# A change to a kernel

A Trainium2 kernel in raw Bass. Each change is traced through the code before it is run; then its result is given, and at the end why.

## The inputs

From the reference program:

~~~python
D_MODEL = 1024
BATCH = 1
SEQ = 512
DEPTH = 2
CHUNK = 64
N_META = 16
EPS = 1e-6
NEG_INF = -1e30
FFN_RESIDUAL = 0.5
D_FF = 2816
D_CONV = 512
CONV_WIDTH = 3
D_SSM = 512
SSM_GROUP = 16
SSM_GROUPS = D_SSM // SSM_GROUP
SSM_STATE = 64
DT_MIN = 0.001
DT_MAX = 0.1
D_IN_EVEN = 3 * D_CONV + D_SSM
D_MIX_EVEN = D_CONV + D_SSM
N_HEADS = 16
N_KV_HEADS = 4
Q_PER_KV = N_HEADS // N_KV_HEADS
HEAD_DIM = 64
D_QKV = (N_HEADS + 2 * N_KV_HEADS) * HEAD_DIM
WINDOW = 128
WINDOW_CHUNKS = WINDOW // CHUNK
N_EVEN = (DEPTH + 1) // 2
N_ODD = DEPTH // 2
kernel_name = 'hybrid_conv_s5_swa_macaron_trunk'
~~~

The reference program's inputs, by name, type and shape:

~~~text
x: float32 [1, 512, 1024]
meta_tokens: float32 [16, 1024]
norm_ff1: float32 [2, 1024]
ff1_w_gate: float32 [2, 1024, 2816]
ff1_w_up: float32 [2, 1024, 2816]
ff1_w_down: float32 [2, 2816, 1024]
norm_mix: float32 [2, 1024]
even_w_in: float32 [1, 1024, 2048]
conv_w: float32 [1, 3, 512]
ssm_lambda_re: float32 [1, 32, 64]
ssm_lambda_im: float32 [1, 32, 64]
ssm_log_step: float32 [1, 32]
ssm_b_re: float32 [1, 32, 64, 16]
ssm_b_im: float32 [1, 32, 64, 16]
ssm_c_re: float32 [1, 32, 16, 64]
ssm_c_im: float32 [1, 32, 16, 64]
ssm_d: float32 [1, 512]
glu_w: float32 [1, 512, 512]
glu_b: float32 [1, 512]
even_w_out: float32 [1, 1024, 1024]
attn_w_qkv: float32 [1, 1024, 1536]
attn_q_norm: float32 [1, 64]
attn_k_norm: float32 [1, 64]
attn_sinks: float32 [1, 16]
attn_w_o: float32 [1, 1024, 1024]
norm_ff2: float32 [2, 1024]
ff2_w_gate: float32 [2, 1024, 2816]
ff2_w_up: float32 [2, 1024, 2816]
ff2_w_down: float32 [2, 2816, 1024]
~~~

## The kernel

This version passes the check below. Parts that the changes do not touch are left out, as marked.

~~~python
import math
from contextlib import ExitStack
import concourse.bass as bass
from concourse import mybir
F32 = mybir.dt.float32
F32R = mybir.dt.float32r
I32 = mybir.dt.int32
ALU = mybir.AluOpType
ACT = mybir.ActivationFunctionType
AX_X = mybir.AxisListType.X
P = 128
ARENA = 11300
BLK = 16
UNITW = BLK * P
def trunk_program(nc, a, out, stop=None):
# ... lines 16 to 29 left out
    NT = SEQ // P
    NH = a["attn_sinks"].shape[1]
    HD = a["attn_q_norm"].shape[1]
    NKV = (a["attn_w_qkv"].shape[2] // HD - NH) // 2
    QP = NH // NKV
# ... lines 35 to 38 left out
    NB = NT * NKV
# ... lines 40 to 43 left out
    FF = [(0, 0)]
# ... lines 45 to 49 left out
    ATT = (FF[2][0] + FU, FF[2][1] + FJ)
    WO = (ATT[0] + 2 + NKV, ATT[1] + 2 * NKV)
    FF.append((WO[0] + KD // 2, WO[1] + KD))
# ... lines 53 to 62 left out
    with ExitStack() as ctx:
# ... lines 64 to 72 left out
        raw = sb("raw", [P, 2, UNITW])
# ... lines 74 to 132 left out
        (q_hat, k_all, va, vs, vm, bias, s_all, pn_m, p_w, p_m, stat, toks, keyn, rq, nq, sink_t, dist) = carve(
            [2 * 2 * SEQ, NKV * KROW, NT * 256, NT * 256, NKV * 2 * P, 2 * 2 * 2 * KEYS, 2 * 4 * KEYS, 2 * P, 512, P, 2 * 3 * 4, 6 * 8, 3 * 20, 2 * 16, 3 * 16, NH, P + META])
        q_hat = q_hat.rearrange("p (b c t n) -> p b c t n", b=2, c=NC, t=2)
        k_all = k_all.rearrange("p (g n) -> p g n", g=NKV)
        va = va.rearrange("p (j n) -> p j n", j=NT)
        vs = vs.rearrange("p (j n) -> p j n", j=NT)
        vm = vm.rearrange("p (g c n) -> p g c n", g=NKV, c=2)
# ... lines 140 to 147 left out
        w3h, w3l = act_h[:, NT * 2:NT * 3, 0:512], act_l[:, NT * 2:NT * 3, 0:512]
        raw_landed = [sem("raw_landed0"), sem("raw_landed1")]
        wh_ready, wl_ready = sem("wh_ready"), sem("wl_ready")
        tile_full, tile_evac = sem("tile_full"), sem("tile_evac")
# ... lines 152 to 208 left out
        def _(pool):
# ... lines 210 to 226 left out
            pool.wait_ge(raw_landed[0], 32)
# ... lines 228 to 256 left out
            def exp_of(o, x):
# ... lines 258 to 274 left out
                tt(S(K2), S(KF), S(K1), ALU.subtract)
# ... lines 276 to 310 left out
            tt(S(T2), S(T2), S(T1), ALU.subtract)
# ... lines 312 to 318 left out
            tt(S(CS), S(T0), S(T1), ALU.subtract)
# ... lines 320 to 337 left out
            tt(S(T1), S(T1), S(T2), ALU.subtract)
# ... lines 339 to 341 left out
            def cmul(o_r, o_i, x_r, x_i, y_r, y_i, t0, t1, t2, t3):
# ... lines 343 to 346 left out
                tt(o_r, t0, t1, ALU.subtract)
# ... lines 348 to 363 left out
            tt(v3(bb4), v3(bb4), tmp5, ALU.subtract)
# ... lines 365 to 369 left out
            for hf in range(KC // 2):
# ... lines 371 to 384 left out
                while k < NCH - 1:
# ... lines 386 to 392 left out
                    tt(cv[:, :, k + 1:k + 1 + n], ta, tb, ALU.subtract)
# ... lines 394 to 408 left out
            def table(ft, x_a, row_a, x_b, row_b, lo, n, at):
# ... lines 410 to 420 left out
                tt(buf, buf, ptmp[:, 0:w], ALU.subtract)
# ... lines 422 to 477 left out
            tt(d0[:, 0:P], d1, d0[:, 0:P], ALU.subtract)
# ... lines 479 to 518 left out
            for g_ in range(2, NKV):
# ... lines 520 to 524 left out
        def _(sp):
            def load_unit(c, i, sources):
                wait(sp, wl_ready, c - 1 + 2 * i)
                for src, b0, nk in sources:
                    m = src.shape[2]
                    sp.dma_start(raw[:, c % 2, b0 * P:b0 * P + nk * m].rearrange("p (k m) -> p k m", k=nk), src).then_inc(raw_landed[c % 2], 16)
# ... lines 531 to 572 left out
            kv = slice(NH * HD, (NH + 2 * NKV) * HD)
            for n in range(2):
                load_unit(ATT[0] + n, 0, [(w_qkv[:, 4 * n + 2 * m:4 * n + 2 * m + 2, kv], 2 * m * 4, 2) for m in range(2)])
            with sp.Fori(0, NKV // 2) as i:
# ... lines 577 to 579 left out
            with sp.Fori(0, KD // 4) as i:
                for s in range(2):
                    two_column_tiles(w_o, WO[0], s, i)
# ... lines 583 to 593 left out
        def _(pe):
# ... lines 595 to 612 left out
            def x_job(u, j, pair, slot, blocks, col, m=None, new_unit=True):
                if new_unit:
                    pe.wait_ge(wl_ready, u + 1)
                wait(pe, tile_evac, j - 1)
# ... lines 617 to 621 left out
            def output_tile(d):
                pe.wait_ge(tile_evac, FF[3][1] + FJ - KD + d + 1)
# ... lines 624 to 638 left out
            def ffn(n, col):
                m = FFNORM[n]
                u0, j0 = FF[n]
                done = 0
                for part, nf in enumerate(PART):
                    def gate_up(i, m=None):
                        for s in range(2):
                            u, j = u0 + s + 2 * i, j0 + 2 * s + 4 * i
                            if m == 0 and s == 0:
                                first_job(col)
                                first_scale()
                                pe.wait_ge(wl_ready, 1)
# ... lines 651 to 661 left out
                    j0 += 2 * nf
                    done += nf
                    def down(i):
                        for s in range(2):
                            pe.wait_ge(wl_ready, u0 + s + 2 * i + 1)
                            pe.wait_ge(tile_evac, j0 + s + 2 * i - 1)
# ... lines 668 to 680 left out
                    j0 += KD
# ... lines 682 to 713 left out
            def u_chunks(i):
                pe.wait_ge(tile_evac, MIX[1] + in_at["u", i] + 1)
# ... lines 716 to 768 left out
            for p in range(4 * KC):
                stages(2 * p)
                if p % 2 == 0:
                    pe.wait_ge(wl_ready, MIX[0] + p // 2 + 1)
                pe.wait_ge(tile_evac, MIX[1] + p - 1)
# ... lines 774 to 789 left out
            pe.wait_ge(wl_ready, GLU[0] + 1)
# ... lines 791 to 799 left out
            for j in range(2):
                pe.wait_ge(tile_evac, GLU[1] + j - 1)
# ... lines 802 to 805 left out
            for j in range(2, KC):
                pe.wait_ge(tile_evac, GLU[1] + j - 1)
                glu_blocks(j, 0, KC).then_inc(tile_full, 1)
            for d in range(KD):
                if d % 2 == 0:
                    pe.wait_ge(wl_ready, WOUT[0] + d // 2 + 1)
                pe.wait_ge(tile_evac, WOUT[1] + d - 1)
# ... lines 813 to 826 left out
            u0, j0 = ATT
            KVW = 2 * NKV * HD
# ... lines 829 to 844 left out
            pe.wait_ge(wl_ready, u0 + 1)
# ... lines 846 to 850 left out
            pe.wait_ge(wl_ready, u0 + 2)
            for tile_at in token_tiles:
                key_value(1, *tile_at).then_inc(kv_full, 1)
            def query_part(g, t, half, sums=None):
                slot = (u0 + g) % 2
                if half == 0:
                    if t == 0:
                        pe.wait_ge(wl_ready, u0 + 2 + g + 1)
                    if g:
                        pe.wait_ge(tile_evac, j0 + 2 * g + t - 1)
                        if t == 1:
                            pe.wait_ge(hn_var, g)
                c0, width, _ = REAL
                for k in range(half * KD // 2, (half + 1) * KD // 2):
                    b = t * KD + k
                    for q, (w, x) in enumerate(((wh, xh), (wh, xl), (wl, xh))):
                        last = nc.tensor.matmul(ps[:, 2 + t, :], w[:, slot, b * P:(b + 1) * P], x[:, k, c0:c0 + width],
                                                start=(k == 0 and q == 0), stop=(k == KD - 1 and q == 2))
                    if sums is not None:
                        at = 2 * (k - half * KD // 2)
                        query_sums(sums, at, at + 2)
                if half:
                    last.then_inc(tile_full, 1)
            def query_sums(g, c0=0, c1=NC):
                if c0 == 0:
                    pe.wait_ge(hn_sq, 2 * g + 2)
                    pe.wait_ge(tile_evac, j0 + 2 * g + 2)
                for c in range(c0, c1):
                    last = nc.tensor.matmul(ps[:, 3, 2 * c:2 * c + 2], q_squares[:, c * P:(c + 1) * P], pair_ones[:, 0:P:HD], start=True, stop=True)
                if c1 == NC:
                    last.then_inc(hn_sum, 1)
            def keys_t():
                pe.wait_ge(key_ready, NT + 1)
                for b in range(2):
                    nc.tensor.transpose(ps[:, 1, b * META:(b + 1) * META], r[0:META, b * P:(b + 1) * P], ident[0:META, 0:META])
                    for t in range(NT):
                        at = t % 2 * 256 + b * P
                        last = nc.tensor.transpose(ps[:, 6 + b, t * P:(t + 1) * P], (t_a, t_c)[t // 2][:, at:at + P], ident[:])
                    last.then_inc(kt_full, 1)
            def scores(n):
                g, j = divmod(n, NT)
                if j == 0:
                    pe.wait_ge(qn_step, QSTEPS * (g + 1))
                    pe.wait_ge(kt_act, g // 2 + 1)
                    pe.wait_ge(kt_dve, 1 + (g + 1) // 2)
                wait(pe, s_evac, n)
                for c in range(2):
                    at = (2 * j + c) * CH
                    for hh in range(2):
                        rows = slice(hh * HD, (hh + 1) * HD)
                        q_in = q_hat[rows, g % 2, 2 * j + c, :, :].rearrange("p t n -> p (t n)")
                        o = ps[:, 4 + hh, c * KEYS:(c + 1) * KEYS]
                        nc.tensor.matmul(o[:, 0:P], q_in, k_all[rows, g, at:at + P], start=True, stop=True)
                        last = nc.tensor.matmul(o[:, P:KEYS], q_in, k_all[rows, g, CH + SEQ:CH + SEQ + META + 1], start=True, stop=True)
                last.then_inc(s_full, 1)
            def probs_t(n):
                pe.wait_ge(pn_ready, n + 1)
                wait(pe, pw_evac, n)
                wait(pe, pm_evac, n)
                for k in range(4):
                    nc.tensor.transpose(ps[:, 6, k * P:(k + 1) * P], (t_a, t_c)[n % 2][:, k * P:(k + 1) * P], ident[:])
                nc.tensor.transpose(ps[:, 7, 0:P], pn_m[:, n % 2, :], ident[:]).then_inc(pt_full, 1)
            def values(n):
                g, j = divmod(n, NT)
                pe.wait_ge(pm_evac, n + 1)
                pe.wait_ge(pw_evac, n + 1)
                wait(pe, ol_done, n - 1)
                for c, x in enumerate((vs, va)):
                    o = ps[:, n % 2, c * P:(c + 1) * P]
                    nc.tensor.matmul(o, vm[:, g, c, :], p_m, start=True, stop=False)
                    for hh in range(2):
                        last = nc.tensor.matmul(o[hh * HD:(hh + 1) * HD], x[:, j, g * HD:(g + 1) * HD], p_w[:, (2 * c + hh) * P:(2 * c + hh + 1) * P], start=False, stop=True)
                last.then_inc(o_full, 1)
            for t in range(2):
                for half in range(2):
                    query_part(0, t, half)
            keys_t()
            query_sums(0)
            query_part(1, 0, 0)
            query_part(1, 0, 1)
            scores(0)
            query_part(1, 1, 0)
            scores(1)
            query_part(1, 1, 1)
            def out_part(d, k0, k1, sums=None):
                c0, width, _ = REAL
# ... lines 937 to 943 stand in the diff
                        pe.wait_ge(s_evac, NB)
                pe.wait_ge(ol_done, NT * ((k1 + 1) // 2))
                for k in range(k0, k1):
                    b = d % 2 * KD + k
                    for q, (w, x) in enumerate(((wh, act_h), (wh, act_l), (wl, act_h))):
                        last = nc.tensor.matmul(ps[:, 2 + d, :], w[:, (WO[0] + d // 2) % 2, b * P:(b + 1) * P], x[:, k, c0:c0 + width],
                                                start=(k == 0 and q == 0), stop=(k == KD - 1 and q == 2))
                    if sums is not None:
                        query_sums(sums, NT * (k - k0), NT * (k - k0 + 1))
                return last
            fill = {8: [(0, 0, 2)], 9: [(0, 2, 4)], 10: [(1, 0, 1)], 11: [(1, 1, 2)], 12: [(1, 2, 4)], 13: [(0, 4, 6)], 14: [(2, 0, 4)], 15: [(1, 4, 6), (2, 4, 6)]}
            for n in range(NB):
                g, j = divmod(n, NT)
                probs_t(n)
                if n + 2 < NB:
                    scores(n + 2)
                sums = g + 1 if j == 0 and g + 1 < NKV else None
                if g + 2 < NKV:
                    query_part(g + 2, j // 2, j % 2, sums)
                for d, k0, k1 in fill.get(n, ()):
                    out_part(d, k0, k1, sums)
                values(n)
            out_part(3, 0, 6)
            for d in range(4):
                out_part(d, KD - 2, KD).then_inc(tile_full, 1)
            for d in range(4, KD):
                c0, width, _ = REAL
                if d % 2 == 0:
                    pe.wait_ge(wl_ready, WO[0] + d // 2 + 1)
                if d >= 6:
                    pe.wait_ge(tile_evac, WO[1] + d - 5)
                for k in range(KD):
                    b = d % 2 * KD + k
                    block = lambda w, w3: w3[:, b // 4, b % 4 * P:(b % 4 + 1) * P] if d < 6 else w[:, (WO[0] + d // 2) % 2, b * P:(b + 1) * P]
                    for q, (w, x) in enumerate(((block(wh, w3h), act_h), (block(wh, w3h), act_l), (block(wl, w3l), act_h))):
                        last = nc.tensor.matmul(ps[:, d - 4, :], w, x[:, k, c0:c0 + width], start=(k == 0 and q == 0), stop=(k == KD - 1 and q == 2))
                last.then_inc(tile_full, 1)
            ffn(3, REAL)
        @block.scalar
        def _(act):
            def split_high(c, i, jobs):
                act.wait_ge(raw_landed[c % 2], 32 * (c // 2 + 1) + 32 * i)
                wait(act, tile_full, jobs)
                nc.scalar.activation(wh[:, c % 2, :], raw[:, c % 2, :], ACT.Copy).then_inc(wh_ready, 1)
            def norm_input(m, d, col, evacuated):
                cols = span(col)
                act.wait_ge(*evacuated)
                nc.scalar.activation(sq[:, cols], h[:, d, cols], ACT.Square).then_inc(sq_done, 1)
                scaled_high(m, d, col)
            def scaled_high(m, d, col):
                cols = span(col)
                nc.scalar.activation(xh[:, d, cols], h[:, d, cols], ACT.Copy,
                                     scale=vec[:, GAIN[m] + d:GAIN[m] + d + 1] if isinstance(d, int) else vec[:, bass.ds(d + GAIN[m], 1)]).then_inc(xh_done, 1)
            def root_mean(m, col):
                cols = span(col)
                act.wait_ge(var_ready, scaled(m))
                nc.scalar.activation(sq[:, cols], sq[:, cols], ACT.Sqrt).then_inc(sd_ready, 1)
            def output_tile(d):
                act.wait_ge(fin_full, d + 1)
                nc.scalar.activation(arena[:, d * SEQ:(d + 1) * SEQ], ps[:, 4 + d % 4, :], ACT.Copy).then_inc(fin_evac, 1)
            def ffn(n, col):
                m = FFNORM[n]
                u0, j0 = FF[n]
                cols = span(col)
                done = 0
                for part, nf in enumerate(PART):
                    def gate_up(i, first=False):
                        for s in range(2):
                            j, k = j0 + 2 * s + 4 * i, done + s + 2 * i
                            split_high(u0 + s + 1, i, j)
                            if first and s == 0 and n:
                                root_mean(m, col)
                            act.wait_ge(tile_evac, j + 1)
                            nc.scalar.activation(t_b[:, cols], t_a[:, cols], ACT.Silu).then_inc(silu_done[n], 1)
                            act.wait_ge(gated[n], k + 1)
                            nc.scalar.activation(act_h[:, s + 2 * i, cols], t_c[:, cols], ACT.Copy).then_inc(act_h_done[n], 1)
                    gate_up(0, part == 0)
                    with act.Fori(1, nf // 2) as i:
                        gate_up(i)
                    u0 += nf
                    j0 += 2 * nf
                    done += nf
                    def down(i, last=False):
                        for s in range(2):
                            if not (last and s == 1):
                                split_high(u0 + s + 1, i, j0 + s + 2 * i)
                            if part == 1 and n == 3 and 2 * i + s:
                                output_tile(2 * i + s - 1)
                            if part == 1 and n < 3:
                                norm_input(m + 1, s + 2 * i, col, (tile_evac, j0 + s + 2 * i + 1))
# ... lines 1034 to 1041 left out
                    j0 += KD
# ... lines 1043 to 1058 left out
            act.wait_ge(raw_landed[0], 32)
            GW = KD * P
            nc.scalar.activation(wh[:, 0, 0:GW], raw[:, 0, 0:GW], ACT.Copy).then_inc(gate_split[0], 1)
# ... lines 1062 to 1065 left out
            for d in range(KD):
                scaled_high(0, d, ALL)
                if d == KD // 2:
                    nc.scalar.activation(wh[:, 0, GW:2 * GW], raw[:, 0, GW:2 * GW], ACT.Copy).then_inc(wh_ready, 1)
            act.wait_ge(tok_r, 2)
            for t in range(NT):
                nc.scalar.activation(t_c[:, t * P:(t + 1) * P], ident[:], ACT.Copy, scale=tok[:, 1, t:t + 1]).then_inc(r_diag, 1)
            nc.scalar.activation(t_b[0:META, 0:META], ident[0:META, 0:META], ACT.Copy, scale=tok[0:META, 1, NT:NT + 1]).then_inc(r_diag, 1)
# ... lines 1074 to 1078 left out
            def chunks_evac(i):
                act.wait_ge(yf, YN[f"u{i}"])
                nc.scalar.activation(uc4[0:NCH].rearrange("c g (t h) -> c t g h", t=T),
                                     Y[0:NCH, :].rearrange("c (t g h) -> c t g h", t=T, g=GT), ACT.Copy).then_inc(ye, 1)
            def tables_evac(i):
                act.wait_ge(xf, XN[f"l{i}"])
                nc.scalar.activation(blt, X, ACT.Copy).then_inc(xe, 1)
# ... lines 1086 to 1089 left out
            def y_high(i):
                act.wait_ge(yf, YN[f"y{i}"])
                nc.scalar.activation(act_h[:, 2 * KC + i, :].rearrange("p (c b t) -> p b t c", b=2, t=4),
                                     ps[:, 6:8, 0:4 * NCH].rearrange("p b (t c) -> p b t c", t=4), ACT.Copy).then_inc(yth_done, 1)
            def conv_high(i):
                act.wait_ge(dve_mix, 5 * i + 5)
                nc.scalar.activation(act_h[:, i, :], t_a[:], ACT.Copy).then_inc(yah_done, 1)
# ... lines 1097 to 1120 left out
            conv_high(2)
            split_mix(8)
            gelu(3)
            y_high(3)
            conv_high(3)
            split_high(WOUT[0], 0, GLU[1])
            for k in range(KC):
                act.wait_ge(tile_full, GLU[1] + k + 1)
                nc.scalar.activation(halves(t_b, ALL), banks(2 * (k % 2), ALL), ACT.Sigmoid,
                                     bias=vec[:, V_GLUB + k:V_GLUB + k + 1]).then_inc(tile_evac, 1)
                act.wait_ge(yb_prod, k + 1)
                nc.scalar.activation(act_h[:, KC + k, :], t_a[:], ACT.Copy).then_inc(ybh_done, 1)
            def project(u0, j0, col, m):
                with act.Fori(0, KD // 4) as i:
                    for s in range(2):
                        split_high(u0 + s + 1, i, j0 + 2 * s + 4 * i)
                        for n in range(2):
                            norm_input(m, 2 * s + n + 4 * i, col, (tile_evac, j0 + 2 * s + n + 4 * i + 1))
            project(*WOUT, ALL, 2)
            ffn(1, ALL)
            ffn(2, ALL)
            u0, j0 = ATT
            split_high(u0 + 1, 0, j0)
            act.wait_ge(kv_half, 1)
            split_high(u0 + 2, 0, 0)
            KW = NKV * HD
            for n, (bank, width) in enumerate(((4, META), (5, P), (6, P), (7, P), (0, P))):
                act.wait_ge(kv_full, n + 1)
                wait(act, key_sum, n - 1)
                nc.scalar.activation(t_b[0:width, n % 2 * KW:(n % 2 + 1) * KW], ps[0:width, bank, 0:KW], ACT.Square).then_inc(key_sq, 1)
                if n == 0:
                    act.wait_ge(tok_ready, 1)
                    for c in range(4):
                        rows = slice(c * 32, c * 32 + META)
                        last = nc.scalar.activation(vm[rows, :, c // 2, c % 2 * HD:(c % 2 + 1) * HD], ps[0:META, bank, KW:2 * KW].rearrange("p (g n) -> p g n", g=NKV),
                                                    ACT.Copy, scale=toks[0:META, 0, 0:1])
                else:
                    for out_v, rows in windows(None, n - 1):
                        last = nc.scalar.activation(out_v, ps[rows, bank, KW:2 * KW], ACT.Copy, scale=toks[rows, 0, n:n + 1])
                last.then_inc(value_evac, 1)
            split_high(u0 + 3, 0, 0)
            def query_tile(g, t):
                act.wait_ge(tile_full, j0 + 2 * g + t + 1)
                wait(act, hn_sum, g)
                if g == 0:
                    act.wait_ge(key_ready, NT + 1)
                by_chunk = lambda x: x.rearrange("p (c n) -> p c n", c=NC)
                nc.scalar.activation(q_squares.rearrange("p (c t n) -> p c t n", c=NC, t=2)[:, :, t, :], by_chunk(ps[:, 2 + t, :]), ACT.Square).then_inc(hn_sq, 1)
                if g >= 2:
                    act.wait_ge(s_full, NT * (g - 1))
                nc.scalar.activation(q_hat[:, g % 2, :, t, :], by_chunk(ps[:, 2 + t, :]), ACT.Copy, scale=vec[:, V_QN:V_QN + 1]).then_inc(tile_evac, 1)
            def key_tile(g):
                act.wait_ge(kt_full, g // 2 + 1)
                for half in range(2):
                    last = nc.scalar.activation(k_all[half * HD:(half + 1) * HD, g, CH:CH + SEQ], ps[0:HD, 6 + g // 2, :], ACT.Copy, scale=vec[0:HD, V_KN:V_KN + 1])
                last.then_inc(kt_act, 1)
            def exps(n):
                st = stat[:, n % 2]
                act.wait_ge(nm_ready, n + 1)
                for k in range(4):
                    p = s_all[:, n % 2, k, 0:KEYS]
                    last = nc.scalar.activation(p, p, ACT.Exp, bias=st[:, 0, k:k + 1], accum_out=st[:, 1, k:k + 1])
                last.then_inc(es_ready, 1)
            def probs(n):
                act.wait_ge(pt_full, n + 1)
                nc.scalar.activation(p_w, ps[:, 6, :], ACT.Copy).then_inc(pw_evac, 1)
            def out_high(n):
                g, j = divmod(n, NT)
                act.wait_ge(o_full, n + 1)
                nc.scalar.activation(act_h[:, 2 * g:2 * g + 2, META + j * P:META + (j + 1) * P].rearrange("p t (c n) -> p t c n", c=2),
                                     ps[:, n % 2, 0:2 * P].rearrange("p (c t n) -> p t c n", c=2, t=2), ACT.Copy).then_inc(oh_done, 1)
            for t in range(2):
                query_tile(0, t)
            key_tile(0)
            split_high(u0 + 4, 0, j0 + 2)
            key_tile(2)
            query_tile(1, 0)
            exps(0)
            query_tile(1, 1)
            exps(1)
# ... lines 1201 to 1217 stand in the diff
                norm_input(5, d, REAL, (tile_evac, WO[1] + d + 1))
            ffn(3, REAL)
            act.wait_ge(fin_full, KD)
            last = (KD - 1) * SEQ
            nc.scalar.activation(arena[:, last + SEQ // 2:last + SEQ], ps[:, 4, SEQ // 2:SEQ], ACT.Copy).then_inc(fin_half[1], 1)
        @block.vector
        def _(dve):
            v = nc.vector
            def split_low(c, i):
                dve.wait_ge(wh_ready, c + 2 * i + 1)
                v.tensor_tensor(wl[:, c % 2, :], raw[:, c % 2, :], wh[:, c % 2, :].bitcast(F32), ALU.subtract).then_inc(wl_ready, 1)
            def tile(pair, col):
                return banks(2 * pair, col)
            def clear_sums(m):
                v.memset(ssq[:], 0.0).then_inc(ssq_step, 1)
            def norm_input(m, d, col):
                cols = span(col)
                dve.wait_ge(sq_done, KD * (m - 1) + d + 1)
                dve.wait_ge(ssq_step, (KD + 1) * (m - 1) + d + 1)
                v.tensor_tensor(ssq[:, cols], ssq[:, cols], sq[:, cols], ALU.add).then_inc(ssq_step, 1)
                scaled_low(m, d, col)
            def scaled_low(m, d, col):
                cols = span(col)
                dve.wait_ge(xh_done, KD * m + d + 1)
                gain = vec[:, GAIN[m] + d:GAIN[m] + d + 1] if isinstance(d, int) else vec[:, bass.ds(d + GAIN[m], 1)]
                v.scalar_tensor_tensor(xl[:, d, cols], h[:, d, cols], gain, xh[:, d, cols].bitcast(F32), ALU.mult, ALU.subtract).then_inc(x_ready, 1)
            def rms(m, col):
                cols = span(col)
                dve.wait_ge(ssum_full, m + 1)
                v.tensor_scalar(halves(sq, col), banks(4, col), 1.0 / DM, EPS, ALU.mult, ALU.add).then_inc(var_ready, 1)
                dve.wait_ge(sd_ready, scaled(m))
                v.reciprocal(r[:, cols], sq[:, cols]).then_inc(r_ready, 1)
                dve.wait_ge(r_ready, scaled(m))
            def residual(d, j, pair, scale, m, col):
                dve.wait_ge(tile_full, j + 1)
                hd = halves(h[:, d, :], col)
                v.scalar_tensor_tensor(hd, tile(pair, col), scale, hd, ALU.mult, ALU.add).then_inc(tile_evac, 1)
                if m is not None:
                    norm_input(m, d, col)
            def ffn(n, col):
                m = FFNORM[n]
                u0, j0 = FF[n]
                cols = span(col)
                done = 0
                for part, nf in enumerate(PART):
                    def gate_up(i, first=False):
                        for s in range(2):
                            j, k = j0 + 2 * s + 4 * i, done + s + 2 * i
                            split_low(u0 + s + 1, i)
                            if first and s == 0:
                                rms(m, col) if n else first_scale()
                            dve.wait_ge(tile_full, j + 1)
                            v.tensor_tensor(halves(t_a, col), tile(0, col), halves(r, col), ALU.mult).then_inc(tile_evac, 1)
                            dve.wait_ge(tile_full, j + 2)
                            wait(dve, act_ready[n], k)
                            v.tensor_tensor(halves(t_c, col), tile(1, col), halves(r, col), ALU.mult).then_inc(tile_evac, 1)
                            dve.wait_ge(tile_evac, j + 2)
                            dve.wait_ge(silu_done[n], k + 1)
                            v.tensor_tensor(t_c[:, cols], t_c[:, cols], t_b[:, cols], ALU.mult).then_inc(gated[n], 1)
                            dve.wait_ge(act_h_done[n], k + 1)
                            v.tensor_tensor(act_l[:, s + 2 * i, cols], t_c[:, cols], act_h[:, s + 2 * i, cols].bitcast(F32), ALU.subtract).then_inc(act_ready[n], 1)
                        if first and n == 0:
                            ssm_parameters()
                    gate_up(0, part == 0)
                    with dve.Fori(1, nf // 2) as i:
                        gate_up(i)
                    u0 += nf
                    j0 += 2 * nf
                    done += nf
                    more = m + 1 if part == 1 and n < 3 else None
                    if more is not None:
                        clear_sums(more)
                    def down(i, last=False):
                        for s in range(2):
                            if not (last and s == 1):
                                split_low(u0 + s + 1, i)
                            residual(s + 2 * i, j0 + s + 2 * i, s, 0.5, more, col)
                    if part == 1 and n == 3:
                        with dve.Fori(0, KD // 2 - 1) as i:
                            down(i)
# ... lines 1298 to 1302 left out
                    j0 += KD
# ... lines 1304 to 1317 left out
            v.tensor_tensor(wl[:, 0, 0:GW], raw[:, 0, 0:GW], wh[:, 0, 0:GW].bitcast(F32), ALU.subtract).then_inc(gate_split[1], 1)
# ... lines 1319 to 1323 left out
            dve.wait_ge(wh_ready, 1)
            v.tensor_tensor(wl[:, 0, GW:2 * GW], raw[:, 0, GW:2 * GW], wh[:, 0, GW:2 * GW].bitcast(F32), ALU.subtract).then_inc(wl_ready, 1)
# ... lines 1326 to 1342 left out
            def states(i):
# ... lines 1344 to 1354 left out
                v.tensor_tensor(z_g[:, :, 1:NCH], later(sq[:]), later(zs), ALU.subtract).then_inc(z_step, 1)
# ... lines 1356 to 1363 left out
            def y_low(i):
                dve.wait_ge(yth_done, i + 1)
                by_time = lambda x: x.rearrange("p (c b t) -> p b t c", b=2, t=4)
                v.tensor_tensor(by_time(act_l[:, 2 * KC + i, :]), ps[:, 6:8, 0:4 * NCH].rearrange("p b (t c) -> p b t c", t=4),
                                by_time(act_h[:, 2 * KC + i, :]).bitcast(F32), ALU.subtract).then_inc(ye, 1)
            def split_mix(k):
                split_low(MIX[0] + k, 0)
            def evac(p):
# ... lines 1372 to 1376 left out
                v.tensor_tensor(halves(dst, ALL), tile(p % 2, ALL), halves(r, ALL), ALU.mult).then_inc(tile_evac, 1)
            def conv(i):
                dve.wait_ge(tile_evac, MIX[1] + in_at["xa", i] + 1)
# ... lines 1380 to 1384 left out
            def conv_gate(i):
                dve.wait_ge(tile_evac, MIX[1] + in_at["b", i] + 1)
                v.tensor_tensor(t_a[:], t_a[:], t_c[:], ALU.mult).then_inc(dve_mix, 1)
            def conv_low(i):
                dve.wait_ge(yah_done, i + 1)
                v.tensor_tensor(act_l[:, i, :], t_a[:], act_h[:, i, :].bitcast(F32), ALU.subtract).then_inc(ya_ready, 1)
# ... lines 1391 to 1454 left out
            for k in range(KC):
# ... lines 1456 to 1458 left out
                dve.wait_ge(tile_evac, GLU[1] + k + 1)
                v.tensor_tensor(t_a[:], t_b[:], t_c[:], ALU.mult).then_inc(yb_prod, 1)
                dve.wait_ge(ybh_done, k + 1)
                v.tensor_tensor(act_l[:, KC + k, :], t_a[:], act_h[:, KC + k, :].bitcast(F32), ALU.subtract).then_inc(yb_ready, 1)
            def project(u0, j0, col, m):
                clear_sums(m)
                with dve.Fori(0, KD // 4) as i:
                    for s in range(2):
                        split_low(u0 + s + 1, i)
                        for n in range(2):
                            residual(2 * s + n + 4 * i, j0 + 2 * s + n + 4 * i, n, 1.0, m, col)
# ... lines 1470 to 1472 left out
            u0, j0 = ATT
# ... lines 1474 to 1504 left out
            def key_sums(n):
                dve.wait_ge(key_sq, n + 1)
                width = P if n else META
                v.tensor_reduce(ssk[0:width, NKV * n:NKV * (n + 1)], t_b[0:width, n % 2 * 256:(n % 2 + 1) * 256].rearrange("p (g n) -> p g n", g=NKV),
                                AX_X, ALU.add).then_inc(key_sum, 1)
            def key_norms(n0, n1):
                dve.wait_ge(key_sum, n1)
                by_tile = lambda x: x[:, NKV * n0:NKV * n1].rearrange("p (t g) -> p t g", g=NKV)
                of_tok = lambda x: x[:, n0:n1].unsqueeze(2).to_broadcast([P, n1 - n0, NKV])
                key(v.tensor_tensor(by_tile(ssk), by_tile(ssk), of_tok(r2_tok), ALU.mult))
                flat = lambda x: x[:, NKV * n0:NKV * n1]
# ... lines 1516 to 1518 left out
                for n in range(n0, n1):
                    dve.wait_ge(value_evac, n + 1)
                    width = P if n else META
                    bank = (4, 5, 6, 7, 0)[n]
                    dst = (t_a, t_c)[(n - 1) // 2][:, (n - 1) % 2 * 256:((n - 1) % 2 + 1) * 256] if n else r[0:META, 0:256]
                    by_head = lambda x: x.rearrange("p (g n) -> p g n", g=NKV)
                    v.tensor_tensor(by_head(dst), by_head(ps[0:width, bank, 0:256]),
                                    ky[0:width, NKV * n:NKV * (n + 1)].unsqueeze(2).to_broadcast([width, NKV, HD]), ALU.mult).then_inc(key_ready, 1)
            def key_tile(g):
                for half in range(2):
                    last = v.tensor_scalar(k_all[half * HD:(half + 1) * HD, g, CH:CH + SEQ], ps[HD:P, 6 + g // 2, :], vec[HD:P, V_KN:V_KN + 1], None, ALU.mult)
                last.then_inc(kt_dve, 1)
            def query_var(g):
                dve.wait_ge(hn_sum, g + 1)
                if g >= 2:
                    dve.wait_ge(qn_step, QSTEPS * (g - 1))
                by_chunk = lambda x: x.rearrange("p (c h) -> p c h", h=2)
                v.tensor_tensor(by_chunk(nq[:, g % 2, :]), by_chunk(ps[:, 3, 0:2 * NC]), r2_chunk[:, 0:NC].unsqueeze(2).to_broadcast([P, NC, 2]), ALU.mult).then_inc(hn_var, 1)
            def softmax(n):
                g, j = divmod(n, NT)
                st = stat[:, n % 2]
                if j == 0 and g >= 2:
                    dve.wait_ge(prep, count[f'bias{g}'])
                dve.wait_ge(s_full, n + 1)
                for c in range(2):
                    for hh in range(2):
                        col = 2 * (2 * j + c) + hh
                        last = v.scalar_tensor_tensor(s_all[:, n % 2, 2 * c + hh, 0:KEYS], ps[:, 4 + hh, c * KEYS:(c + 1) * KEYS], rq[:, g % 2, col:col + 1],
                                                      bias[:, g % 2, 1 if j == 0 and c == 0 else 0, hh, :], ALU.mult, ALU.add)
                last.then_inc(s_evac, 1)
                dve.wait_ge(s_evac, n + 1)
                v.tensor_reduce(st[:, 0, 0:4], s_all[:, n % 2, :, 0:KEYS], AX_X, ALU.max, negate=True).then_inc(nm_ready, 1)
            def normed(n):
                st = stat[:, n % 2]
                dve.wait_ge(es_ready, n + 1)
                v.reciprocal(st[:, 2, 0:4], st[:, 1, 0:4]).then_inc(rd_ready, 1)
                dve.wait_ge(rd_ready, n + 1)
                wait(dve, pt_full, n - 1)
                p = s_all[:, n % 2, :, :]
                by_tile = lambda x: x.rearrange("p (k n) -> p k n", k=4)
                of_den = lambda w: st[:, 2, 0:4].unsqueeze(2).to_broadcast([P, 4, w])
                v.tensor_tensor(by_tile((t_a, t_c)[n % 2][:, 0:4 * P]), p[:, :, 0:P], of_den(P), ALU.mult)
                v.tensor_tensor(by_tile(pn_m[:, n % 2, :])[:, :, 0:META + 1], p[:, :, P:KEYS], of_den(META + 1), ALU.mult).then_inc(pn_ready, 1)
            def probs_meta(n):
                dve.wait_ge(pt_full, n + 1)
                v.tensor_copy(p_m, ps[:, 7, 0:P]).then_inc(pm_evac, 1)
            def out_low(n):
                g, j = divmod(n, NT)
                dve.wait_ge(oh_done, n + 1)
                cols = lambda x: x[:, 2 * g:2 * g + 2, META + j * P:META + (j + 1) * P].rearrange("p t (c n) -> p t c n", c=2)
                v.tensor_tensor(cols(act_l), ps[:, n % 2, 0:2 * P].rearrange("p (c t n) -> p t c n", c=2, t=2),
                                cols(act_h).bitcast(F32), ALU.subtract).then_inc(ol_done, 1)
            dve.wait_ge(prep, count["att_consts"])
            split_low(u0 + 1, 0)
            tstep(v.memset(keyn[:, 0, 0:NKV], 1.0))
            token_norms()
            split_low(u0 + 2, 0)
            for n in range(3):
                key_sums(n)
            key_norms(0, 3)
            for n in range(3, 5):
                key_sums(n)
            key_norms(3, 5)
            split_low(u0 + 3, 0)
            dve.wait_ge(kt_full, 2)
            for b in range(2):
                src = slice(b * HD, (b + 1) * HD)
                for half in range(2):
                    last = v.tensor_scalar(k_all[half * HD:(half + 1) * HD, b:NKV:2, CH + SEQ:CH + SEQ + META], ps[src, 1, 0:2 * META].rearrange("p (g n) -> p g n", g=2),
                                           vec[src, V_KN:V_KN + 1], None, ALU.mult)
            last.then_inc(kt_dve, 1)
            query_var(0)
            key_tile(1)
            softmax(0)
            split_low(u0 + 4, 0)
            key_tile(3)
            normed(0)
            softmax(1)
            for n in range(NB):
                g, j = divmod(n, NT)
# ... lines 1599 to 1615 stand in the diff
                    split_low(WO[0] + d // 2 + 1, 0)
                dve.wait_ge(tile_full, WO[1] + d + 1)
                hd = h[:, d, META:L]
                v.tensor_tensor(hd, ps[:, 2 + d if d < 4 else d - 4, :], hd, ALU.add).then_inc(tile_evac, 1)
                norm_input(5, d, REAL)
            ffn(3, REAL)
            dve.wait_ge(fin_full, KD)
            last = (KD - 1) * SEQ
            v.tensor_copy(arena[:, last:last + SEQ // 2], ps[:, 4 + (KD - 1) % 4, 0:SEQ // 2]).then_inc(fin_half[0], 1)
_INS = ['x', 'meta_tokens', 'norm_ff1', 'ff1_w_gate', 'ff1_w_up', 'ff1_w_down', 'norm_mix', 'even_w_in', 'conv_w',
        'ssm_lambda_re', 'ssm_lambda_im', 'ssm_log_step', 'ssm_b_re', 'ssm_b_im', 'ssm_c_re', 'ssm_c_im', 'ssm_d',
        'glu_w', 'glu_b', 'even_w_out', 'attn_w_qkv', 'attn_q_norm', 'attn_k_norm', 'attn_sinks', 'attn_w_o',
        'norm_ff2', 'ff2_w_gate', 'ff2_w_up', 'ff2_w_down']
def kernel(**inputs):
    import numpy as _np
    import concourse.bacc as _bacc
    from concourse import mybir as _mybir
    from concourse.bass_utils import run_bass_kernel_spmd as _run
    nc = _bacc.Bacc("TRN2", target_bir_lowering=False, num_devices=1)
    arrays, args = {}, {}
    for name in _INS:
        arr = _np.ascontiguousarray(inputs[name])
        arrays[f"in_{name}"] = arr
        args[name] = nc.dram_tensor(f"in_{name}", arr.shape, _mybir.dt.from_np(arr.dtype), kind="ExternalInput").ap()
    out = nc.dram_tensor("out", arrays["in_x"].shape, _mybir.dt.float32, kind="ExternalOutput").ap()
    trunk_program(nc, args, out)
    res = _run(nc, [arrays], core_ids=[0])
    return res.results[0]["out"]
~~~

## The check

Each version is built for the chip and then run in the instruction-level simulator with its race detector on. The run must end, and the outputs must be finite and agree with the reference within bounds. A version can fail by a data race, a semaphore race, a deadlock, NaN or inf, wrong values, a read of memory that it has not written, or a refusal by the build. The simulator fills memory that was never written with NaN and refuses most reads of bytes that still belong to an earlier tile. The race detector takes semaphore waits and drains, with what follows from them, as order. Queue order serves between TensorE's matmuls and transposes, except in the row-tile case below; on another engine it does not order a compute instruction's write after an earlier compute instruction's read, whatever the distance. It also counts as data races, when nothing orders them, two engines on one PSUM bank and 32-partition quadrant, reads included; two matmuls from different row tiles of one tiling mode into one bank and quadrant; and two Pool instructions in which different Q7 cores both read or both write the same 16 partitions, the cores being counted from each operand's start partition. A wait on an engine's compute instruction covers its earlier compute instructions. Most reads of SBUF or PSUM bytes last written under another tensor's name are refused, padding included.

## Change 1, to the kernel above

~~~diff
--- before.py
+++ after.py
@@ -937,7 +937,7 @@
                 if k0 == 0:
                     pe.wait_ge(wl_ready, WO[0] + d // 2 + 1)
                     if d < 2:
-                        pe.wait_ge(tile_evac, j0 + 2 * NKV)
+                        pe.wait_ge(tile_evac, j0 + 2 * NKV - 1 + d)
                         if d:
                             pe.wait_ge(hn_var, NKV)
                     else:
@@ -1201,17 +1201,16 @@
             for n in range(NB):
                 g = n // NT
                 probs(n)
+                if g + 2 < NKV and n % 2 == 1:
+                    query_tile(g + 2, n % NT // 2)
                 if n + 2 < NB:
                     exps(n + 2)
-                if g + 2 < NKV and n % 2 == 1:
-                    query_tile(g + 2, n % NT // 2)
                 out_high(n)
                 if n % NT == 0 and g + 2 <= NKV:
                     split_high(u0 + 4 + (g + 1) % 2, (g + 1) // 2, j0 + 2 * (g + 2))
-                if n == NB - NT:
-                    c = WO[0] + 2
-                    act.wait_ge(raw_landed[c % 2], 32 * (c // 2 + 1))
-                    nc.scalar.activation(w3h, raw[:, c % 2, :].rearrange("p (t n) -> p t n", t=NT), ACT.Copy).then_inc(wh_ready, 1)
+                c = WO[0] + 2
+                act.wait_ge(raw_landed[c % 2], 32 * (c // 2 + 1))
+                nc.scalar.activation(w3h, raw[:, c % 2, :].rearrange("p (t n) -> p t n", t=NT), ACT.Copy).then_inc(wh_ready, 1)
             for d in range(KD):
                 if d in (4, 6):
                     split_high(WO[0] + d // 2 + 1, 0, WO[1] + d)
@@ -1599,17 +1598,16 @@
                 probs_meta(n)
                 if n + 1 < NB:
                     normed(n + 1)
-                if j == 1 and g + 1 < NKV:
-                    query_var(g + 1)
                 if n + 2 < NB:
                     softmax(n + 2)
+                if j == 0 and g + 1 < NKV:
+                    query_var(g + 1)
                 out_low(n)
                 if j == 2 and g + 2 <= NKV:
                     split_low(u0 + 4 + (g + 1) % 2, (g + 1) // 2)
-                if n == NB - NT:
-                    c = WO[0] + 2
-                    dve.wait_ge(wh_ready, c + 1)
-                    v.tensor_tensor(w3l, raw[:, c % 2, :].rearrange("p (t n) -> p t n", t=NT), w3h.bitcast(F32), ALU.subtract).then_inc(wl_ready, 1)
+                c = WO[0] + 2
+                dve.wait_ge(wh_ready, c + 1)
+                v.tensor_tensor(w3l, raw[:, c % 2, :].rearrange("p (t n) -> p t n", t=NT), w3h.bitcast(F32), ALU.subtract).then_inc(wl_ready, 1)
             clear_sums(5)
             for d in range(KD):
                 if d in (4, 6):
~~~

### Trace

1. Hunks in order.
 - PE `out_part`: the wait on `tile_evac` before the first write of banks 2 and 3 goes from `j0 + 2 * NKV` to `j0 + 2 * NKV - 1 + d`.
 - ACT loop, first part: `query_tile(g + 2, ...)` moves from after `exps(n + 2)` to before it. It touches `q_squares`, `q_hat`, banks 2 and 3, `hn_sq`, `tile_evac`.
 - ACT loop, second part: the guard `if n == NB - NT:` is gone. The wait on `raw_landed`, the copy into `w3h` and the increment of `wh_ready` now stand in the body of `for n in range(NB)`.
 - DVE loop, first part: `query_var(g + 1)` moves after `softmax(n + 2)` and its condition goes from `j == 1` to `j == 0`. It touches bank 3, `nq`, `hn_var`.
 - DVE loop, second part: the same guard is gone around the wait on `wh_ready`, the subtraction into `w3l` and the increment of `wl_ready`.

2. Constants. NT = 512/128 = 4, NKV = 4, NB = 16, KD = 8. `ATT = (u0, j0)`, and `WO = (ATT[0] + 2 + NKV, ATT[1] + 2 * NKV)` gives WO = (u0+6, j0+8).

3. First hunk. Can PE write bank 2 or 3 before ACT has read the last query tile there? The evacuation of tile (g, t) is number j0 + 2g + t + 1. Bank 2 last holds (3, 0), number j0+7; bank 3 last holds (3, 1), number j0+8. The new wait gives j0+7 for d = 0 and j0+8 for d = 1. Bank 3 then also holds the sums of head 3, and `pe.wait_ge(hn_var, NKV)` still stands for d = 1. The `tile_evac` increment sits on the second ACT read, and a wait on it covers the earlier `Square` read. The looser count matches the bank exactly.

4. ACT move of `query_tile`. Does n = 1 have what it waits for before `exps(3)`? Tile (2, 0) needs `tile_full` j0+5, which comes from `query_part(2, 0, 1)` on PE at n = 1, and `s_full >= NT * (g - 1)` = 4, which comes from `scores(3)` on PE at n = 1. `scores(3)` waits for `s_evac` 3, from `softmax(2)`, which DVE issues at n = 0. Nothing in that chain needs `exps(3)`. At n = 5, `s_full` 8 comes from `scores(7)` at n = 5, which needs `softmax(6)` from DVE's n = 4, likewise independent of `exps(7)`. The move by itself makes no cycle.

5. DVE move of `query_var`. At n = 0 it is `query_var(1)`, waiting for `hn_sum` 2. PE at n = 0 has sums = 1 and passes it to `query_part(2, 0, 0, sums)`; `query_sums(1)` waits for `hn_sq` 4 and `tile_evac` j0+4, both from `query_tile(1, 0)` and `query_tile(1, 1)` before ACT's loop. PE reaches that after `probs_t(0)` and `scores(2)`, whose needs (`pn_ready` 1, `s_evac` 2) are met before DVE's loop. So `hn_sum` 2 arrives. The next PE write to bank 3 is `query_part(2, 1, 0)`, at n = 2, behind `hn_var` 2. For g = 2 and 3 `query_var` waits on `qn_step`, raised by code in left-out lines; that is not settled here.

6. The guard removed on ACT. Which unit does it wait for at n = 0? c = WO[0] + 2 = u0+8. The line is `act.wait_ge(raw_landed[c % 2], 32 * (c // 2 + 1))`, so 32 counts for every unit of that parity up to and including u0+8. `split_high` uses the same formula, so each unit contributes 32, and the wait means that unit u0+8 has landed.

7. When can SP load u0+8? `load_unit` begins with `wait(sp, wl_ready, c - 1 + 2 * i)`, which for absolute unit u0+8 is `wl_ready` u0+7, meaning that units up to u0+6 have had their low split. The query and output loads (577 to 579, `two_column_tiles`) are partly left out, but raw has only two slots, and u0+8 takes the slot of u0+6, which must be split first. Loads are in unit order on SP as well.

8. Who raises `wl_ready` to u0+7? On DVE, `split_low(u0 + 3, 0)` and `split_low(u0 + 4, 0)` run before the loop, so `wl_ready` is u0+5 on entry. In the loop `split_low(u0 + 4 + (g + 1) % 2, (g + 1) // 2)` runs only at j == 2:
 - n = 2: unit u0+5, `wl_ready` u0+6.
 - n = 6: u0+4 with i = 1, so unit u0+6, `wl_ready` u0+7.
 - n = 10: u0+5 with i = 1, unit u0+7, `wl_ready` u0+8.
 The old position, n = 12, came after all three.

9. DVE at n = 0. After `probs_meta(0)`, `normed(1)`, `softmax(2)`, `query_var(1)` and `out_low(0)`, it skips the j == 2 split and meets `dve.wait_ge(wh_ready, c + 1)`, which is u0+9. `wl_ready` is still u0+5.

10. ACT at n = 0. `split_high` runs for u0+5 (g = 0: u0 + 4 + 1, i = 0), which needs raw of u0+5 (SP waits for `wl_ready` u0+4, met) and `tile_full` j0+4 (met). `wh_ready` becomes u0+6. The next instruction waits for raw of u0+8. That needs `wl_ready` u0+7; DVE holds it at u0+5.

11. Could another engine break it? The `wl_ready` increments for these units come only from DVE's `split_low` and the `w3l` subtraction, and DVE stands at n = 0. `wh_ready` comes from ACT's `split_high` and the `w3h` copy, and ACT stands at n = 0. SP can load u0+6 on `wl_ready` u0+5, but u0+7 needs u0+6. The cycle is DVE waits for ACT, ACT waits for SP's u0+8, SP waits for DVE. PE runs on to `probs_t(2)`, whose `pn_ready` 3 needs DVE's `normed(2)` of n = 1, and stops too. The wait cannot be met on any schedule.

12. Does a race come first? The work of n = 0 before the stall is the old work except for the earlier `query_var(1)`, whose bank 3 read follows `hn_sum` 2 and precedes `hn_var` 2. Its `nq` slot 1 has no earlier head, since g < 2. The `w3h` write is never started, so overwriting activation columns or repeating it sixteen times is never met.

13. Weighing. The reordered query work and the narrowed wait hold on the printed lines, apart from the unseen `qn_step` producer. The unguarded third-unit split stalls ACT, DVE and SP in the first trip, for certain. The forecast is a deadlock at n = 0, ahead of the surplus `wh_ready` and `wl_ready` counts that fifteen extra trips would bring.

Verdict before the run: it deadlocks (chance of passing: 1 in 100).

### Result

The version deadlocked.

~~~text
DeadlockException: Deadlock detected!
simulate(): machine quiescent with 18 timeline(s) still parked — deadlock:
  core 0 I-10024: parked on SemWait { wait: SyncWait { sync_type: semaphore, id: 101, ant_name: Some("raw_landed1"), wait_mode: sem_ge_imm, wait_value: Some(2176), wait_reg: None }, receive_overhead_ns: 8 }
  core 0 I-1055: parked on SemWait { wait: SyncWait { sync_type: semaphore, id: 187, ant_name: Some("s_evac"), wait_mode: sem_ge_imm, wait_value: Some(4), wait_reg: None }, receive_overhead_ns: 35 }
[cut]
~~~

## Trying a fix

Steps 6 to 11 found it: `raw_landed1` 2176 is 32 * 68, unit u0+8 = 135 with u0 = 127, and `s_evac` 4 needs `softmax(3)`, behind DVE's stall. The rest is cut. Both `n == NB - NT` guards must return, after the unit splits.

~~~diff
--- before.py
+++ after.py
@@ -1209,7 +1209,8 @@
                 if n % NT == 0 and g + 2 <= NKV:
                     split_high(u0 + 4 + (g + 1) % 2, (g + 1) // 2, j0 + 2 * (g + 2))
-                c = WO[0] + 2
-                act.wait_ge(raw_landed[c % 2], 32 * (c // 2 + 1))
-                nc.scalar.activation(w3h, raw[:, c % 2, :].rearrange("p (t n) -> p t n", t=NT), ACT.Copy).then_inc(wh_ready, 1)
+                if n == NB - NT:
+                    c = WO[0] + 2
+                    act.wait_ge(raw_landed[c % 2], 32 * (c // 2 + 1))
+                    nc.scalar.activation(w3h, raw[:, c % 2, :].rearrange("p (t n) -> p t n", t=NT), ACT.Copy).then_inc(wh_ready, 1)
             for d in range(KD):
                 if d in (4, 6):
@@ -1606,7 +1607,8 @@
                 if j == 2 and g + 2 <= NKV:
                     split_low(u0 + 4 + (g + 1) % 2, (g + 1) // 2)
-                c = WO[0] + 2
-                dve.wait_ge(wh_ready, c + 1)
-                v.tensor_tensor(w3l, raw[:, c % 2, :].rearrange("p (t n) -> p t n", t=NT), w3h.bitcast(F32), ALU.subtract).then_inc(wl_ready, 1)
+                if n == NB - NT:
+                    c = WO[0] + 2
+                    dve.wait_ge(wh_ready, c + 1)
+                    v.tensor_tensor(w3l, raw[:, c % 2, :].rearrange("p (t n) -> p t n", t=NT), w3h.bitcast(F32), ALU.subtract).then_inc(wl_ready, 1)
             clear_sums(5)
             for d in range(KD):
~~~

At n = 12 the units up to u0+7 have been split, so `wl_ready` is u0+8, SP can load u0+8, and each count rises once for it. The remaining risk is the moved query work, which the stall hid: `query_var(3)` at n = 8 waits for `hn_sum` 4 and `qn_step` of head 1, both reachable, and bank 3 stays ordered by `hn_sum`, `hn_var` and `tile_evac`. Only the left-out `qn_step` code is unseen, a small doubt. Chance of passing: 93 in 100.

The patched version passed the check.

The patch cures the cycle, giving up the unguarded split and keeping the moved `query_tile`, `query_var` and narrowed wait; no run tested each of the three by itself, and none was on a chip.

"Both `n == NB - NT` guards must return" is too strong: on the printed lines the block could also stand behind the loop. "Only the left-out `qn_step` code is unseen" is false: part of SP's loads and of Pool's code is left out too.

## Why change 1 failed

The rule comes from the code: a wait needs increments that do not depend on it. In the kernel before the change, `if n == NB - NT:` put the block at `n` = 12, after the DVE splits at `n` = 2 and 6, which bring `wl_ready` to the u0+7 that the load needs, and after the one at `n` = 10, which keeps the counts in unit order. A chip would hang too (not run); the Trainium skill's page "Debugging Trainium Hangs" names an unsatisfiable set of semaphore waits as a usual cause.

The trace in hindsight. The verdict before the run was right. Steps 6 to 10 decided it, and the printed wait on `raw_landed1` fits step 6. The value `u0` = 127 is read back from that wait, because lines that lead to `u0` are left out.

Step 11 is false in "PE runs on to `probs_t(2)`": PE stops earlier, at `n` = 1, in `values(1)`. That waits for `pm_evac` 2 and `pw_evac` 2, while DVE and ACT, parked at `n` = 0, have raised each only to 1.

Step 7 rested partly on left-out load lines, and step 5 left the `qn_step` producer open. The patched version keeps the moved `query_var`, the moved `query_tile` and the narrowed `tile_evac` wait, so the check found no fault in them together. The surplus `wh_ready` and `wl_ready` counts of step 13 are absent from it.

To carry over. When a guard around a semaphore wait inside an unrolled loop is removed, evaluate the wait at the first trip and list which later trips, on every engine of the chain, supply the increments it needs.
